# A change to a kernel

A Trainium2 kernel in Tile. Each change is traced through the code before it is run; then its result is given, and at the end why.

## The inputs

From the reference program:

~~~python
D_MODEL = 1024
BATCH = 1
SEQ = 1024
DEPTH = 1
N_META = 16
HEAD_DIM = 64
MIX_WIDTH = D_MODEL
W_A = MIX_WIDTH // 2
W_B = MIX_WIDTH - W_A
N_HEADS_A = W_A // HEAD_DIM
N_HEADS_B = W_B // HEAD_DIM
CONV_A_WIDTH = 3
CONV_B_WIDTH = 31
IN_PROJ_WIDTH = 3 * W_A + 2 * W_B
D_FF = ((8 * D_MODEL // 3 + 255) // 256) * 256
RMS_EPS = 1e-6
LN_EPS = 1e-5
kernel_name = "hybrid_shortconv_conformer_block"
_drawn_inputs = setup_inputs
def setup_inputs(seed: int = 0) -> dict:
    key = jax.random.key(seed)
    ks = jax.random.split(key, 20)
    f32 = jnp.float32
    def nrm(k, shape, scale):
        return jax.random.normal(k, shape, f32) * scale
    def gain(k, n):
        return jnp.ones((DEPTH, n), f32) + 0.05 * jax.random.normal(k, (DEPTH, n), f32)
    return {
        "x": jax.random.normal(ks[0], (BATCH, SEQ, D_MODEL), f32),
        "meta_tokens": nrm(ks[1], (N_META, D_MODEL), 1.0),
        "pre_mix_norm": gain(ks[2], D_MODEL),
        "w_in": nrm(ks[3], (DEPTH, D_MODEL, IN_PROJ_WIDTH), D_MODEL ** -0.5),
        "conv_a_w": nrm(ks[4], (DEPTH, CONV_A_WIDTH, W_A), CONV_A_WIDTH ** -0.5),
        "conv_b_w": nrm(ks[5], (DEPTH, CONV_B_WIDTH, W_B), CONV_B_WIDTH ** -0.5),
        "conv_b_bias": nrm(ks[6], (DEPTH, W_B), 0.02),
        "ln_b_gain": gain(ks[7], W_B),
        "ln_b_bias": nrm(ks[8], (DEPTH, W_B), 0.02),
        "w_out": nrm(ks[9], (DEPTH, MIX_WIDTH, D_MODEL), MIX_WIDTH ** -0.5),
        "post_mix_norm": gain(ks[10], D_MODEL),
        "pre_ffn_norm": gain(ks[11], D_MODEL),
        "w_gate": nrm(ks[12], (DEPTH, D_MODEL, D_FF), D_MODEL ** -0.5),
        "w_up": nrm(ks[13], (DEPTH, D_MODEL, D_FF), D_MODEL ** -0.5),
        "w_down": nrm(ks[14], (DEPTH, D_FF, D_MODEL), D_FF ** -0.5),
        "post_ffn_norm": gain(ks[15], D_MODEL),
    }
def setup_inputs(seed=0):
    import zlib
    import numpy as np
    out = dict(_drawn_inputs(seed))
    spreads = {}
    factors = {'conv_b_bias': 3.372, 'ln_b_bias': 6.503}
    for name, (base, spread) in spreads.items():
        noise = np.random.default_rng([zlib.crc32(name.encode()), seed]).standard_normal(out[name].shape)
        drawn = base * np.exp(spread * noise) if base else spread * noise
        out[name] = __import__('jax').numpy.asarray(drawn.astype(out[name].dtype))
    for name, factor in factors.items():
        out[name] = (out[name] * factor).astype(out[name].dtype)
    return out
~~~

## The kernel

This version passes the check below. Parts that the changes do not touch are left out, as marked.

~~~python
from contextlib import ExitStack
import concourse.bass as bass
import concourse.tile as tile
from concourse import mybir
from concourse.masks import make_identity
from concourse._compat import with_exitstack
F32 = mybir.dt.float32
F32R = mybir.dt.float32r
I32 = mybir.dt.int32
AF = mybir.ActivationFunctionType
ALU = mybir.AluOpType
PSUM = bass.MemoryType.PSUM
P = 128
D = 1024
SEQ = 1024
META = 16
PAD = 4
TT = PAD + META + SEQ
T3 = TT // 3
CA = 3
CB = 31
TC = SEQ + CA - 1
C3 = TC // 3
G0 = CB - 1 - META - PAD
DFF = 2816
KD = D // P
NF = DFF // P
NP = NF // 2
HALF = SEQ // 2
RMS_EPS = 1e-6
LN_EPS = 1e-5
MAGIC = 1597463007.0
RSCALE = -1.0 / 8192.0
LOW = 2000
HEAD = (1, 6, 7, 7)
O_MIX = 0
O_CA = O_MIX + KD
O_CB = O_CA + 4 * CA
O_CBB = O_CB + 4 * CB
O_LG = O_CBB + 4
O_LB = O_LG + 4
NPAR = O_LB + 4
@with_exitstack
def hybrid_block(ctx: ExitStack, tc: tile.TileContext, xT, x, w_in, w_out, w_gate, w_up, w_down, par, g_post, g_ffn, g_out, out):
    nc = tc.nc
    const = ctx.enter_context(tc.tile_pool(name="const", bufs=1))
    dram = ctx.enter_context(tc.tile_pool(name="dram", bufs=1, space=bass.MemoryType.DRAM))
    wp = ctx.enter_context(tc.tile_pool(name="wp", bufs=3))
    xg = ctx.enter_context(tc.tile_pool(name="xg", bufs=8))
    sm = ctx.enter_context(tc.tile_pool(name="sm", bufs=2))
    tp = ctx.enter_context(tc.tile_pool(name="tp", bufs=5))
    pa = ExitStack()
    aux = pa.enter_context(tc.tile_pool(name="aux", bufs=2, space=PSUM))
    ident = const.tile([P, P], F32, name="ident")
    make_identity(nc, ident)
    pw = aux.tile([P, 512], F32, tag="a", name="warm")
    for i in range(12):
        nc.tensor.matmul(pw[:, :P], ident, ident, start=True, stop=True)
    ones = const.tile([P, P], F32, name="ones")
    nc.vector.memset(ones, 1.0 / 512.0)
    pr = const.tile([P, NPAR], F32, name="pr")
    def big(name, dt=F32R, pool=None):
        return (pool or xg).tile([P, 2 * TT if pool is None else 4 * HALF], dt, tag="x", name=name)
    def blocks(t):
        return t[:, : 4 * HALF].rearrange("p (a b) -> p a b", a=4)
    def load_unit(src, name):
        ws = wp.tile([P, D], F32, tag="ws", name=f"ws_{name}", bufs=3)
        nc.sync.dma_start(ws, src)
        return ws
    def split_unit(ws, name, eng=None):
        wh = wp.tile([P, D], F32R, tag="wh", name=f"wh_{name}")
        wl = wp.tile([P, D], F32R, tag="wl", name=f"wl_{name}")
        nc.scalar.copy(wh, ws)
        (eng or nc.gpsimd).tensor_tensor(wl, ws, wh.bitcast(F32), op=ALU.subtract)
        return wh, wl
    def unit(src, name, eng=None):
        return split_unit(load_unit(src, name), name, eng)
    def mm3(o, lh, ll, rh, rl, start, stop, again=False):
        nc.tensor.matmul(o, lh, rh, start=start, stop=False, skip_group_check=again)
        nc.tensor.matmul(o, lh, rl, start=False, stop=False, skip_group_check=again)
        nc.tensor.matmul(o, ll, rh, start=False, stop=stop, skip_group_check=again)
    def rsqrt_n(ss, inv_n, eps, n, name, more=None):
        v = sm.tile([P, 16], F32, tag="v", name=f"v_{name}")
        b = sm.tile([P, 16], I32, tag="b", name=f"b_{name}")
        s = sm.tile([P, 16], F32, tag="s", name=f"s_{name}")
        t = sm.tile([P, 16], F32, tag="tt", name=f"t_{name}")
        v, b, s, t = v[:, :n], b[:, :n], s[:, :n], t[:, :n]
        nc.vector.tensor_scalar(v, ss, inv_n, eps, op0=ALU.mult, op1=ALU.add)
        if more is not None:
            nc.vector.tensor_scalar(v, more, inv_n, v, op0=ALU.mult, op1=ALU.add)
        nc.vector.tensor_scalar(b, v.bitcast(I32), 1, None, op0=ALU.logical_shift_right)
        nc.vector.tensor_scalar(s.bitcast(I32), b, -1.0, MAGIC, op0=ALU.mult, op1=ALU.add)
        for k in (3.0, 12.0, 768.0):
            if n == 1:
                nc.vector.tensor_scalar(t, s, v, s, op0=ALU.mult, op1=ALU.mult)
            else:
                nc.vector.tensor_tensor(t, s, s, op=ALU.mult)
                nc.vector.tensor_tensor(t, t, v, op=ALU.mult)
            nc.vector.scalar_tensor_tensor(s, t, k, s, op0=ALU.subtract, op1=ALU.mult)
        return s
    p1 = ExitStack()
    ya = ExitStack()
    yap = ya.enter_context(tc.tile_pool(name="yap", bufs=8, side="right"))
    gp = p1.enter_context(tc.tile_pool(name="gp", bufs=4))
    ct = p1.enter_context(tc.tile_pool(name="ct", bufs=2))
    ps1 = p1.enter_context(tc.tile_pool(name="ps1", bufs=2, space=PSUM))
    def units_in(m):
        return w_in[m]
    M_B, M_C, M_H, M_V, M_G = 0, 4, 8, 12, 16
# ... lines 110 to 116 left out
    def load_x(k):
        t = tp.tile([P, TT], F32, tag="t", name=f"xs{k}")[:, PAD:]
        nc.sync.dma_start(t, xT[k])
        return t
    w0 = {}
    for n in ("g0", "v0"):
        w0[n] = [wp.tile([P, D], dt, tag=tag, name=f"{tag}_in_{n}", bufs=3) for dt, tag in ((F32, "ws"), (F32R, "wh"), (F32R, "wl"))]
    def load_w0(n, m, c):
        nc.sync.dma_start(w0[n][0][:, c], units_in(m)[:, c])
    def split_w0(n, c):
        ws, wh, wl = w0[n]
        nc.scalar.copy(wh[:, c], ws[:, c])
        nc.vector.tensor_tensor(wl[:, c], ws[:, c], wh[:, c].bitcast(F32), op=ALU.subtract)
    sa = [gp.tile([P, G0 + TT], F32, tag="g", name=f"sa{j}")[:, G0 + PAD :] for j in range(2)]
    def split_x(k):
        h, l, t = xh[k][:, PAD:], xl[k][:, PAD:], xs[k]
        g = pr[:, O_MIX + k : O_MIX + k + 1]
        nc.scalar.activation(h, t, AF.Copy, scale=g)
        nc.vector.scalar_tensor_tensor(l, t, g, h.bitcast(F32), op0=ALU.mult, op1=ALU.subtract)
    def square_x(k):
        t = xs[k]
        if k < 2:
            nc.scalar.activation(sa[k], t, AF.Square)
        else:
            nc.scalar.activation(t, t, AF.Square)
            j = int(k in (3, 5))
            (nc.vector, nc.gpsimd)[j].tensor_tensor(sa[j], sa[j], t, op=ALU.add)
# ... lines 144 to 160 left out
    pg0 = ps1.tile([P, 3, 512], F32, tag="p", name="p_g0")
    pv0 = ps1.tile([P, 3, 512], F32, tag="p", name="p_v0")
    def mm_k(p, w, k, t0, n, parts):
        ks = slice(k * P, (k + 1) * P)
        for j in range(parts):
            ts_ = slice(t0 + j * n, t0 + (j + 1) * n)
            mm3(p[:, j, :n], w[0][:, ks], w[1][:, ks], xh[k][:, ts_], xl[k][:, ts_], k == 0, k == KD - 1)
# ... lines 168 to 170 left out
    NT = SEQ // P
    ss = aux.tile([P, 512], F32, tag="a", name="ss_x")
# ... lines 173 to 176 left out
    sx = sm.tile([P, 16], F32, tag="sx", name="sx")
# ... lines 178 to 181 left out
    rB = gp.tile([P, TT], F32, tag="rB", name="rB", bufs=1)
    nc.gpsimd.memset(rB[:, :PAD], 0.0)
    for i0, i1 in ((NT, NT + 1), (0, 4), (4, 8)):
        pb = aux.tile([P, 512], F32, tag="a", name=f"pb_x{i0}")
# ... lines 186 to 191 left out
    r2 = gp.tile([P, TT], F32, tag="r2", name="r2", bufs=1)
# ... lines 193 to 195 left out
    def glu(a, pgt, pvt, first):
        sg = tp.tile([P, TT], F32, tag="t", name=f"sg{a}")
        sg3 = sg.rearrange("p (a b) -> p a b", a=3)
        if first:
            nc.scalar.copy(sg3, pgt[:, :, :T3])
            vs = tp.tile([P, TT], F32, tag="t", name=f"vs{a}")
# ... lines 202 to 207 left out
        gt = gp.tile([P, G0 + TT], F32, tag="g", name=f"g{a}")
# ... lines 209 to 214 left out
    z = [gp.tile([P, SEQ], F32, tag="z", name=f"z{a}") for a in range(4)]
    wb = lambda a, j: pr[:, O_CB + a * CB + j : O_CB + a * CB + j + 1]
    def conv_head(a):
        nc.scalar.activation(z[a], gpad[a][:, 0:SEQ], AF.Identity, scale=wb(a, 0), bias=pr[:, O_CBB + a : O_CBB + a + 1])
        for j in range(1, HEAD[a]):
            t = ct.tile([P, SEQ], F32, tag="ct", name=f"ct{a}{j}")
            nc.scalar.activation(t, gpad[a][:, j : j + SEQ], AF.Copy, scale=wb(a, j))
            nc.gpsimd.tensor_tensor(z[a], z[a], t, op=ALU.add)
    def conv_tail(pieces, psum=True):
        if psum:
            acc = [aux.tile([P, 512], F32, tag="a", name=f"acc{a}{hf}") for a, hf in pieces]
# ... lines 226 to 237 left out
    def chunk_sum(t, src):
        nc.vector.tensor_tensor(t, src(0), src(1), op=ALU.add)
        nc.vector.tensor_tensor(t, t, src(2), op=ALU.add)
        nc.vector.tensor_tensor(t, t, src(3), op=ALU.add)
        return t
    def spread(col, name):
        pb = aux.tile([P, 512], F32, tag="a", name=f"pb_{name}")
        for i in range(4):
            nc.tensor.transpose(pb[:, i * P : (i + 1) * P], col[:, i : i + 1].broadcast_to([P, P]), ident)
        return pb
    def layer_norm(hf):
        hs = slice(hf * HALF, (hf + 1) * HALF)
        zs = chunk_sum(ct.tile([P, SEQ], F32, tag="ct", name=f"zs{hf}")[:, :HALF], lambda a: z[a][:, hs])
        pm = aux.tile([P, 512], F32, tag="a", name=f"pm{hf}")
        nc.tensor.matmul(pm, ones, zs, start=True, stop=True)
        sq = [ct.tile([P, SEQ], F32, tag="ct", name=f"sq{hf}{i}") for i in range(2)]
# ... lines 254 to 257 left out
        pst = aux.tile([P, 512], F32, tag="a", name=f"pst{hf}")
        for i in range(4):
            nc.tensor.matmul(pst[:, i : i + 1], vs[:, i * P : (i + 1) * P], ones[:, :1], start=True, stop=True)
        var = sm.tile([P, 16], F32, tag="var", name=f"var{hf}")
# ... lines 262 to 276 left out
    def later():
        return tc.high_priority(offset=-LOW)
# ... lines 279 to 281 left out
    def proj(m, name, t0, n, parts):
        w = unit(units_in(m), name)
        p = ps1.tile([P, 3, 512], F32, tag="p", name=f"p_{name}")
        for k in range(KD):
            mm_k(p, w, k, t0, n, parts)
        return p
    def background(a):
        with later():
            conv_head(a)
            if a == 1:
                conv_tail([(0, 0), (0, 1)])
            elif a == 2:
                conv_tail([(1, 0), (2, 0)])
            elif a == 3:
                conv_tail([(3, 0), (1, 1)])
    for a in range(1, 4):
        pgt = proj(M_G + a, f"in_g{a}", 0, T3, 3)
        glu(a, pgt, lambda: proj(M_V + a, f"in_v{a}", 0, T3, 3), False)
        background(a)
    T0 = PAD + META
    rC = r2[:, T0 - CA + 1 :]
    rS = rB[:, T0:]
    for a in range(4):
        pc = proj(M_C + a, f"in_c{a}", T0 - CA + 1, C3, 3)
        cs = tp.tile([P, TT], F32, tag="t", name=f"cs{a}")[:, :TC]
        cs3 = cs.rearrange("p (a b) -> p a b", a=3)
        nc.scalar.copy(cs3, pc[:, :, :C3])
        nc.gpsimd.tensor_tensor(cs, cs, rC, op=ALU.mult)
        ph = proj(M_H + a, f"in_h{a}", T0 - CA + 1, C3, 3)
        nc.vector.tensor_tensor(cs3, ph[:, :, :C3], cs3, op=ALU.mult)
        wa = lambda j: pr[:, O_CA + a * CA + j : O_CA + a * CA + j + 1]
        cv = tp.tile([P, TT], F32, tag="t", name=f"cv{a}")[:, :SEQ]
        nc.scalar.activation(cv, cs[:, 0:SEQ], AF.Copy, scale=wa(0))
        for j in range(1, CA):
            u = tp.tile([P, TT], F32, tag="t", name=f"u{a}{j}")[:, :SEQ]
            nc.scalar.activation(u, cs[:, j : j + SEQ], AF.Copy, scale=wa(j))
            nc.gpsimd.tensor_tensor(cv, cv, u, op=ALU.add)
        nc.gpsimd.tensor_tensor(cv, cv, rS, op=ALU.mult)
        pb = proj(M_B + a, f"in_b{a}", T0, HALF, 2)
        cv2 = cv.rearrange("p (a b) -> p a b", a=2)
        nc.vector.tensor_tensor(cv2, pb[:, 0:2, :], cv2, op=ALU.mult)
        h = yap.tile([P, SEQ], F32R, tag="y", name=f"yh{a}")
        l = yap.tile([P, SEQ], F32R, tag="y", name=f"yl{a}")
        nc.scalar.copy(h, cv)
        nc.vector.tensor_tensor(l, cv, h.bitcast(F32), op=ALU.subtract)
        yh[a], yl[a] = h, l
        if a == 1:
            layer_norm(0)
            with later():
                conv_tail([(2, 1), (3, 1)], psum=False)
    gB = {}
    for name, src in (("post", g_post), ("ffn", g_ffn)):
        t = tp.tile([P, TT], F32, tag="t", name=f"gB_{name}")[:, :D]
        nc.scalar.dma_start(t, src.broadcast_to([P, D]))
        nc.scalar.mul(t, t, RSCALE)
        gB[name] = t
    layer_norm(1)
    p1.close()
    bp = ctx.enter_context(tc.tile_pool(name="bp", bufs=2))
    p2 = ExitStack()
    hp = p2.enter_context(tc.tile_pool(name="hp", bufs=4))
    ps2 = pa.enter_context(tc.tile_pool(name="ps2", bufs=6, space=PSUM))
    jp = ya.enter_context(tc.tile_pool(name="jp", bufs=2))
    hd = [dram.tile([P, D], F32, tag=f"hd{i}", name=f"hd{i}") for i in range(KD)]
    def leave_psum(i, p):
        jk = jp.tile([P, D], F32, tag="jk", name=f"jk{i}")
        s1 = sm.tile([P, 16], F32, tag="s1", name=f"s1_{i}", bufs=3)
        for q in range(2):
            d = slice(q * 512, (q + 1) * 512)
            sq = jp.tile([P, 512], F32, tag="sq", name=f"sq{i}{q}")
            nc.scalar.activation(sq, p[q], AF.Square, accum_out=s1[:, q : q + 1])
            nc.vector.tensor_tensor(jk[:, d], p[q], gB["post"][:, d], op=ALU.mult)
        return jk, s1
    def post_mix(i, jk, s1):
        h = hp.tile([P, D], F32, tag="h", name=f"h{i}")
        nc.sync.dma_start(h, x[i * P : (i + 1) * P, :])
        r1 = rsqrt_n(s1[:, 0:1], 1.0 / D, RMS_EPS, 1, f"pm{i}", s1[:, 1:2])
        nc.vector.scalar_tensor_tensor(h, jk, r1, h, op0=ALU.mult, op1=ALU.add)
        nc.sync.dma_start(hd[i], h)
        return h
    raw = {}
    def ffn_norm(i, h):
        n = tp.tile([P, TT], F32, tag="t", name=f"hn{i}")[:, :D]
        s2 = sm.tile([P, 16], F32, tag="s2", name=f"s2_{i}")
        nc.scalar.activation(n, h, AF.Square, accum_out=s2[:, 0:1])
        r2 = rsqrt_n(s2[:, 0:1], 1.0 / D, RMS_EPS, 1, f"pf{i}")
        nc.vector.scalar_tensor_tensor(n, h, r2, gB["ffn"], op0=ALU.mult, op1=ALU.mult)
        return n
    def residual_x(i):
        h = hp.tile([P, D], F32, tag="h", name=f"h{i}")
        nc.sync.dma_start(h, x[i * P : (i + 1) * P, :])
        return h
    def norm_two(grp, left, hs):
        v = sm.tile([P, 16], F32, tag="s2", name="late1")
        for q, i in enumerate(grp):
            nc.vector.tensor_tensor(v[:, q : q + 1], left[i][1][:, 0:1], left[i][1][:, 1:2], op=ALU.add)
        r = rsqrt_n(v[:, :2], 1.0 / D, RMS_EPS, 2, "pml")
        v2 = sm.tile([P, 16], F32, tag="s2", name="late2")
        n = {}
        for q, i in enumerate(grp):
            nc.vector.scalar_tensor_tensor(hs[i], left[i][0], r[:, q : q + 1], hs[i], op0=ALU.mult, op1=ALU.add)
            n[i] = tp.tile([P, TT], F32, tag="t", name=f"hn{i}")[:, :D]
            nc.scalar.activation(n[i], hs[i], AF.Square, accum_out=v2[:, q : q + 1])
            nc.sync.dma_start(hd[i], hs[i])
        r = rsqrt_n(v2[:, :2], 1.0 / D, RMS_EPS, 2, "pfl")
        for q, i in enumerate(grp):
            nc.vector.scalar_tensor_tensor(n[i], hs[i], r[:, q : q + 1], gB["ffn"], op0=ALU.mult, op1=ALU.mult)
        return n
    def turn(i, n):
        c = slice((i % 4) * P, (i % 4 + 1) * P)
        for q in range(2):
            pt = aux.tile([P, 512], F32, tag="a", name=f"pt{i}_{q}")
            for k in range(4):
                nc.tensor.transpose(pt[:, k * P : (k + 1) * P], n[:, (4 * q + k) * P : (4 * q + k + 1) * P], ident)
            p4 = pt.rearrange("p (a b) -> p a b", a=4)
            nc.scalar.copy(raw[q, i // 4][:, :, c], p4)
            if (q, i // 4) == (0, 0):
                nc.vector.tensor_copy(B11[0][:, :, c], p4)
                nc.vector.tensor_tensor(B11[1][:, :, c], p4, B11[0][:, :, c].bitcast(F32), op=ALU.subtract)
    B11 = [blocks(big(f"B11{j}", pool=bp)) for j in "hl"]
    for q, t in ((0, 0), (1, 1), (0, 1), (1, 0)):
        raw[q, t] = blocks(big(f"raw{q}{t}", F32))
    for grp in ((0, 1, 2), (3, 4, 5), (6, 7)):
        pm = {i: [ps2.tile([P, 512], F32, tag="p", name=f"po{i}{q}") for q in range(2)] for i in grp}
        for k in range(KD):
            w = unit(w_out[k], f"o{grp[0]}_{k}")
            for i in grp:
                c = slice(i * P, (i + 1) * P)
                for q in range(2):
                    d = slice(q * 512, (q + 1) * 512)
                    mm3(pm[i][q], yh[k][:, c], yl[k][:, c], w[0][:, d], w[1][:, d], k == 0, k == KD - 1)
        left = {i: leave_psum(i, pm[i]) for i in grp}
        if grp[-1] < KD - 1:
            for i in grp:
                turn(i, ffn_norm(i, post_mix(i, *left[i])))
    st = psf = None
    def bank(name):
        return (psf or ps2).tile([P, 512], F32, tag="p", name=name)
    def piece(name):
        return st.tile([P, 512], F32, tag="s", name=name)
    def add(o, a, b, eng=None):
        (eng or nc.vector).tensor_tensor(o, a, b, op=ALU.add)
    def sub(o, a, b, eng=None):
        (eng or nc.vector).tensor_tensor(o, a, b, op=ALU.subtract)
    def mul(o, a, b, eng=None):
        (eng or nc.vector).tensor_tensor(o, a, b, op=ALU.mult)
    n_ops = [0]
    def operand(src, name):
        t = wp.tile([P, 2, 512], F32R, tag=("wh", "wl")[n_ops[0] % 2], name=f"op_{name}")
        n_ops[0] += 1
        nc.scalar.copy(t[:, 0, :], src)
        sub(t[:, 1, :], src, t[:, 0, :].bitcast(F32))
        return t
    def split_big(src, name, pools):
        o = [blocks(big(f"{name}{j}", pool=p)) for j, p in zip("hl", pools)]
        for h in range(2):
            s = slice(2 * h, 2 * h + 2)
            nc.scalar.copy(o[0][:, s, :], src[:, s, :])
            sub(o[1][:, s, :], src[:, s, :], o[0][:, s, :].bitcast(F32))
        return o
    def halves(f, o, a, b):
        for h in range(2):
            s = slice(2 * h, 2 * h + 2)
            f(o[:, s, :], a[:, s, :], b[:, s, :])
    names = ("A11", "A12", "A22", "S1", "S2", "S3", "S4")
    gd = {n: [dram.tile([P, 512], F32, tag=f"gd{n}_{j}", name=f"gd{n}_{j}") for j in range(NP)] for n in names}
    class Pair:
        def __init__(self, j):
            self.j, self.u, self.pb, self.v = j, {}, {}, {}
            if j >= 2:
                for i in range(2):
                    self.load(i)
        def load(self, i):
            j = self.j
            for m, src in enumerate((w_gate, w_up)):
                if (m + i) % 2 if j >= 2 else i == 1 or (m, j) == (0, 0):
                    t = tp.tile([P, TT], F32, tag="t", name=f"u{j}{m}{i}")[:, :D]
                else:
                    t = wp.tile([P, D], F32, tag="ws", name=f"u{j}{m}{i}")
                nc.sync.dma_start(t, src[i * NP + j])
                self.u[m, i] = t
        def a_side(self, n, m):
            a11, a12 = self.u[m, 0][:, :512], self.u[m, 0][:, 512:]
            if n not in (1, 2):
                a21, a22 = self.u[m, 1][:, :512], self.u[m, 1][:, 512:]
            if n == 1:
                s = a11
            elif n == 6:
                s1 = self.v["S1", m] = piece(f"S1{self.j}{m}")
                add(s1, a21, a22)
                sub(a21, a11, a21)
                sub(a11, s1, a11)
                s = a11
            elif n == 2:
                s = a12
            elif n == 5:
                s = self.v["S1", m]
            elif n == 7:
                s = a21
            elif n == 3:
                sub(a12, a12, a11)
                s = a12
            else:
                s = a22
            return operand(s, f"{n}_{self.j}{m}")
        def product(self, n, ops):
            where = {1: "x1", 2: "x1", 6: "y1", 5: "y2", 7: "x2", 4: "x2", 3: "y3"}[n]
            for m in range(2):
                if n not in (2, 4):
                    self.pb[where, m] = bank(f"{where}{self.j}{m}")
                p = self.pb[where, m]
                for k in range(4):
                    ks = slice(k * P, (k + 1) * P)
                    mm3(p, ops[m][:, 0, ks], ops[m][:, 1, ks], X[n][0][:, k, :], X[n][1][:, k, :], n not in (2, 4) and k == 0, k == 3, n in (2, 4))
            return lambda: [self.leave(n, m, self.pb[where, m]) for m in range(2)]
        def leave(self, n, m, p):
            v, j = self.v, self.j
            if n == 1:
                v["U2", m] = piece(f"U2{j}{m}")
                nc.scalar.copy(v["U2", m], p)
            elif n == 6:
                add(v["U2", m], p, v["U2", m])
            elif n == 2:
                if m == 0:
                    v["G11"] = piece(f"G11{j}")
                    nc.scalar.activation(v["G11"], p, AF.Silu)
                else:
                    mul(v["G11"], p, v["G11"])
                    self.store("A11", v["G11"])
            elif n == 5:
                v["U4", m] = piece(f"U4{j}{m}")
                add(v["U4", m], p, v["U2", m])
            elif n == 7:
                v["C22", m] = piece(f"C22{j}{m}")
                add(v["C22", m], p, v["U4", m])
                self.glu("C22", m)
            elif n == 3:
                add(v["U4", m], p, v["U4", m])
                self.glu("U4", m)
            else:
                add(v["U2", m], p, v["U2", m])
                self.glu("U2", m)
                if m == 1:
                    self.sums()
        def glu(self, c, m):
            v = self.v
            if m == 0:
                nc.scalar.activation(v[c, 0], v[c, 0], AF.Silu)
            else:
                mul(v[c, 0], v[c, 0], v[c, 1], nc.gpsimd)
        def store(self, name, t):
            nc.sync.dma_start(gd[name][self.j], t)
        def sums(self):
            v = self.v
            g11, g12, g21, g22 = v["G11"], v["U2", 0], v["U4", 0], v["C22", 0]
            self.store("A12", g12)
            self.store("A22", g22)
            s1 = piece(f"GS1{self.j}")
            add(s1, g21, g22, nc.gpsimd)
            self.store("S1", s1)
            sub(g21, g11, g21, nc.gpsimd)
            self.store("S3", g21)
            s2 = piece(f"GS2{self.j}")
            sub(s2, s1, g11, nc.gpsimd)
            self.store("S2", s2)
            s4 = piece(f"GS4{self.j}")
            sub(s4, g12, s2, nc.gpsimd)
            self.store("S4", s4)
    X = {1: B11}
    r11, r21, r12, r22 = raw[0, 0], raw[1, 0], raw[0, 1], raw[1, 1]
    def tsums(i):
        c = slice(i * P, (i + 1) * P)
        sub(r11[:, :, c], r12[:, :, c], r11[:, :, c])
        sub(T2r[:, :, c], r22[:, :, c], r11[:, :, c])
    def split_lo(o, src):
        for h in range(2):
            s = slice(2 * h, 2 * h + 2)
            sub(o[1][:, s, :], src[:, s, :], o[0][:, s, :].bitcast(F32))
    def pair(name, pools):
        return [blocks(big(f"{name}{j}", pool=p)) for j, p in zip("hl", pools)]
    def copy_hi(o, src):
        for h in range(2):
            s = slice(2 * h, 2 * h + 2)
            nc.scalar.copy(o[0][:, s, :], src[:, s, :])
    order = [(j, n) for n in (1, 2) for j in range(2)] + [(j, n) for j in range(2) for n in (6, 5, 7, 3, 4)]
    order += [(j, n) for j in range(2, NP) for n in (1, 6, 2, 5, 7, 3, 4)]
    pairs = {}
    def a_side(s):
        if s >= len(order):
            return
        j, n = order[s]
        if j + 1 < NP and (n == 1 and j >= 2 or n == 6 and j == 1):
            pairs[j + 1] = Pair(j + 1)
        made[s] = [pairs[j].a_side(n, m) for m in range(2)]
    made = {}
    LEAD = 2
    order_ = ExitStack()
    order_.enter_context(tc.manual_schedule())
    late_h = {i: residual_x(i) for i in grp}
    pairs = {0: Pair(0), 1: Pair(1)}
    pairs[0].load(0)
    pairs[1].load(0)
    a_side(0)
    late = norm_two(grp, left, late_h)
    pairs[0].load(1)
    del late_h, left
    ya.close()
    p2.close()
    rp = ctx.enter_context(tc.tile_pool(name="rp", bufs=5, side="right", reuse_waits="tile"))
    st = ctx.enter_context(tc.tile_pool(name="st", bufs=13, reuse_waits="tile"))
    psf = None
    X[2] = pair("B21", (None, None))
    copy_hi(X[2], r21)
    for h in range(2):
        sub(X[2][1][:, 2 * h : 2 * h + 2, :], r21[:, 2 * h : 2 * h + 2, :], X[2][0][:, 2 * h : 2 * h + 2, :].bitcast(F32), nc.gpsimd)
    T2r = blocks(big("T2r", F32))
    a_side(1)
    tsums(0)
    tsums(1)
    last = None
    def t2():
        X[6] = pair("T2", (rp, rp))
        copy_hi(X[6], T2r)
        split_lo(X[6], T2r)
    def t1():
        X[5] = pair("T1", (None, rp))
        copy_hi(X[5], r11)
        split_lo(X[5], r11)
    def t3():
        halves(sub, r12, r22, r12)
        X[7] = pair("T3", (rp, rp))
        copy_hi(X[7], r12)
        split_lo(X[7], r12)
    def b22():
        X[3] = pair("B22", (None, None))
        copy_hi(X[3], r22)
        split_lo(X[3], r22)
    def t4():
        halves(sub, r21, r21, T2r)
        X[4] = pair("T4", (None, None))
        copy_hi(X[4], r21)
        split_lo(X[4], r21)
    extra = {1: t2, 2: t1, 3: t3, 4: b22, 5: t4}
    for s, (j, n) in enumerate(order):
        if s == 2:
            pa.close()
            psf = ctx.enter_context(tc.tile_pool(name="psf", bufs=8, space=PSUM, reuse_waits="tile"))
        done = pairs[j].product(n, made.pop(s))
        if s < 2:
            turn(6 + s, late.pop(6 + s))
            tsums(2 + s)
        if last:
            last()
        if s == 2:
            pairs[1].load(1)
        if s in extra:
            extra[s]()
        a_side(s + LEAD)
        last = done
    gO = tp.tile([P, TT], F32, tag="t", name="gB_out")[:, :D]
    nc.scalar.dma_start(gO, g_out.broadcast_to([P, D]))
    nc.scalar.mul(gO, gO, RSCALE)
    hold = {n: blocks(big(n, F32, p)) for n, p in (("E1", rp), ("E5", rp), ("D11", None), ("D22", None))}
    E1, E5, D11, D22 = (hold[n] for n in ("E1", "E5", "D11", "D22"))
    QX = [bank(f"qx{i}") for i in range(4)]
    QY = [bank(f"qy{i}") for i in range(4)]
    ssq = [[sm.tile([P, 16], F32, tag="sp", name=f"sp{t}{dh}", bufs=4) for dh in range(2)] for t in range(2)]
    def squares(i, dh, src):
        jk = piece(f"jo{i}{dh}")
        nc.scalar.activation(jk, src, AF.Square, accum_out=ssq[i // 4][dh][:, i % 4 : i % 4 + 1])
    hr = {}
    def residual(ti):
        hr[ti] = tp.tile([P, TT], F32, tag="t", name=f"hr{ti}")[:, :D]
        nc.sync.dma_start(hr[ti], hd[ti])
    def scale(ti, r, parts, q, both=False):
        y, dq = parts[q], slice(q * 512, (q + 1) * 512)
        if q == 1 and not both:
            nc.scalar.activation(y, y, AF.Copy, scale=r)
            add(y, y, hr[ti][:, dq], nc.gpsimd)
        else:
            nc.vector.scalar_tensor_tensor(y, y, r, hr[ti][:, dq], op0=ALU.mult, op1=ALU.add)
        return lambda eng: eng.dma_start(out[ti * P : (ti + 1) * P, dq], y)
    work, made, loads = [], {}, {}
    def down(n, an, bside, banks, begin, leave, held=2):
        for j in range(NP - held):
            work.append([n, j, an, bside, [(banks[i], i, j, begin and j == 0, False, not begin, None) for i in range(4)]])
        for j in range(NP - held, NP - 1):
            work.append([n, j, an, bside, []])
        work.append([n, NP - 1, an, bside, [(banks[i], i, j, False, j == NP - 1, not begin, leave) for i in range(4) for j in range(NP - held, NP)]])
    def load(s):
        if s < len(work):
            n, j, an = work[s][:3]
            if s < 3:
                loads[s] = wp.tile([P, D], F32, tag="ws", name=f"a{n}_{j}")[:, :512]
            elif s < 6:
                loads[s] = tp.tile([P, TT], F32, tag="t", name=f"a{n}_{j}")[:, :512]
            else:
                loads[s] = piece(f"a{n}_{j}")
            nc.sync.dma_start(loads[s], gd[an][j])
    ready = {}
    def bsum(s):
        if s < len(work):
            ready[s] = work[s][3](work[s][1])
    def sides(s):
        bsum(s + 1)
        if s < len(work):
            n, j, an = work[s][:3]
            made[n, j] = operand(loads.pop(s), f"da{n}_{j}"), operand(ready.pop(s), f"db{n}_{j}")
    AHEAD = 6
    def run():
        bsum(0)
        for s in range(LEAD):
            sides(s)
        last()
        todo = []
        for s, (n, _, _, _, mms) in enumerate(work):
            for bank_, i, j, b, e, again, leave in mms:
                c = slice(i * P, (i + 1) * P)
                oa, ob = made[n, j]
                mm3(bank_, oa[:, 0, c], oa[:, 1, c], ob[:, 0, :], ob[:, 1, :], b, e, again)
                if e:
                    todo.append(lambda f=leave, i=i, b=bank_: f(i, b))
            load(s + AHEAD)
            sides(s + LEAD)
            if n == 3 and s % NP == 0:
                for ti in range(4):
                    residual(ti)
            if mms and not mms[-1][4]:
                for f in todo[:2]:
                    f()
                todo = todo[2:] + after
                after.clear()
        order_.close()
        for f in todo:
            f()
    after = []
    g0, g1 = gO[:, :512], gO[:, 512:]
    def in_place(f, o, a, b):
        def made(j):
            f(wd[j][o], wd[j][a], wd[j][b])
            return wd[j][o]
        return made
    def leave5(i, p):
        nc.scalar.copy(E5[:, i, :], p)
    def leave1(i, p):
        nc.scalar.copy(E1[:, i, :], p)
    def leave2(i, p):
        squares(i, 0, p)
        mul(D11[:, i, :], p, g0)
    def leave6(i, p):
        add(E1[:, i, :], p, E1[:, i, :])
        sub(E5[:, i, :], E1[:, i, :], E5[:, i, :], nc.gpsimd)
    def leave7(i, p):
        t = D22[:, i, :]
        add(t, p, E1[:, i, :])
        squares(4 + i, 1, t)
        mul(t, t, g1, nc.gpsimd)
    def finish3():
        tot = sm.tile([P, 16], F32, tag="tot", name="tot0")
        add(tot[:, :4], ssq[0][0][:, :4], ssq[0][1][:, :4])
        r = rsqrt_n(tot[:, :4], 1.0 / D, RMS_EPS, 4, "out0")
        def one(ti):
            parts = (D11[:, ti, :], E1[:, ti, :])
            st_ = [scale(ti, r[:, ti : ti + 1], parts, q) for q in range(2)]
            after.append(lambda: [f(nc.sync) for f in st_] + [residual(4 + ti)])
        return [lambda ti=ti: one(ti) for ti in range(4)]
    def leave3(i, p):
        t = E1[:, i, :]
        add(t, p, t)
        squares(i, 1, t)
        mul(t, t, g1, nc.gpsimd)
        if i == 3:
            after.append(lambda: after.extend(finish3()))
    def leave4(i, p):
        t = E5[:, i, :]
        add(t, p, t)
        squares(4 + i, 0, t)
        mul(t, t, g0, nc.gpsimd)
        a, b = (ssq[1][dh][:, i : i + 1] for dh in range(2))
        r = rsqrt_n(a, 1.0 / D, RMS_EPS, 1, f"out{4 + i}", b)
        for q in range(2):
            scale(4 + i, r, (t, D22[:, i, :]), q, i == 3)(nc.sync)
    down(1, "A11", lambda j: wd[j][0], QX, True, leave1)
    down(5, "S1", in_place(sub, 0, 1, 0), QY, True, leave5)
    down(2, "A12", lambda j: wd[j][2], QX, False, leave2)
    down(6, "S2", in_place(sub, 0, 3, 0), QY, False, leave6)
    down(7, "S3", in_place(sub, 1, 3, 1), QX, True, leave7)
    down(3, "S4", lambda j: wd[j][3], QY, True, leave3)
    down(4, "A22", in_place(lambda o, a, b: sub(o, a, b, nc.gpsimd), 2, 2, 0), QX, False, leave4, 3)
    wd = []
    for j in range(NP):
        t = big(f"wd{j}", F32, {0: bp, 1: bp, 2: rp, 3: rp, 10: rp}.get(j))[:, : 2 * D].rearrange("p (a b) -> p a b", a=4)
        nc.sync.dma_start(t, w_down[j].rearrange("p a (b c) -> p (a b) c", b=2))
        wd.append([t[:, i, :] for i in range(4)])
        if j in (1, 3, 5):
            load(j - 1)
            load(j)
    run()
_OUT = (1, SEQ, D)
def kernel(**inputs):
# ... lines 782 to 785 left out
    def cols(v, n):
        v = v.reshape(-1, n, P)
        return np.transpose(v, (2, 1, 0)).reshape(P, -1)
# ... lines 789 to 801 left out
    def units(w, n):
        return w.reshape(KD, P, n, P).transpose(2, 1, 0, 3).reshape(n, P, D)
    arrays = {
# ... lines 805 to 809 left out
        "w_up_u": units(a["w_up"][0], NF),
        "w_down_u": a["w_down"][0].reshape(2, NP, P, D).transpose(1, 2, 0, 3),
        "par": par,
        "g_post": a["post_mix_norm"],
# ... lines 814 to 816 left out
    arrays = {k: np.ascontiguousarray(v) for k, v in arrays.items()}
    nc = bacc.Bacc("TRN2", target_bir_lowering=False, num_devices=1)
    args = [nc.dram_tensor(k, v.shape, mybir.dt.from_np(v.dtype), kind="ExternalInput").ap() for k, v in arrays.items()]
    args.append(nc.dram_tensor("out", (SEQ, D), F32, kind="ExternalOutput").ap())
# ... lines 821 to 825 left out
~~~

## The check

Each version is built for the chip and then run in the instruction-level simulator with its race detector on. The run must end, and the outputs must be finite and agree with the reference within bounds. A version can fail by a data race, a semaphore race, a deadlock, NaN or inf, wrong values, a read of memory that it has not written, or a refusal by the build. The simulator fills memory that was never written with NaN and refuses most reads of bytes that still belong to an earlier tile. Tile gives a tile its slot at its first write; tiles of one tag take their slots in the order in which the code first writes them, while other ready work may be reordered; a deadlock over slots is found when the kernel is built.

## Change 1, to the kernel above

~~~diff
--- before.py
+++ after.py
@@ -444,7 +444,7 @@
             s = slice(2 * h, 2 * h + 2)
             f(o[:, s, :], a[:, s, :], b[:, s, :])
     names = ("A11", "A12", "A22", "S1", "S2", "S3", "S4")
-    gd = {n: [dram.tile([P, 512], F32, tag=f"gd{n}_{j}", name=f"gd{n}_{j}") for j in range(NP)] for n in names}
+    gd = {n: [dram.tile([P, 2, 512], F32R, tag=f"gd{n}_{j}", name=f"gd{n}_{j}") for j in range(NP)] for n in names}
     class Pair:
         def __init__(self, j):
             self.j, self.u, self.pb, self.v = j, {}, {}, {}
@@ -454,7 +454,7 @@
         def load(self, i):
             j = self.j
             for m, src in enumerate((w_gate, w_up)):
-                if (m + i) % 2 if j >= 2 else i == 1 or (m, j) == (0, 0):
+                if i == 1 or (m, j % 2) == (0, 0):
                     t = tp.tile([P, TT], F32, tag="t", name=f"u{j}{m}{i}")[:, :D]
                 else:
                     t = wp.tile([P, D], F32, tag="ws", name=f"u{j}{m}{i}")
@@ -507,7 +507,6 @@
                     nc.scalar.activation(v["G11"], p, AF.Silu)
                 else:
                     mul(v["G11"], p, v["G11"])
-                    self.store("A11", v["G11"])
             elif n == 5:
                 v["U4", m] = piece(f"U4{j}{m}")
                 add(v["U4", m], p, v["U2", m])
@@ -529,24 +528,28 @@
                 nc.scalar.activation(v[c, 0], v[c, 0], AF.Silu)
             else:
                 mul(v[c, 0], v[c, 0], v[c, 1], nc.gpsimd)
-        def store(self, name, t):
-            nc.sync.dma_start(gd[name][self.j], t)
+        def split(self, *names):
+            for name in names:
+                t, o = self.v.pop(name), gd[name][self.j]
+                hi = HI[0][:, n_hi[0] % 4, :]
+                n_hi[0] += 1
+                nc.scalar.copy(hi, t)
+                sub(t.bitcast(F32R), t, hi.bitcast(F32))
+                nc.sync.dma_start(o[:, 0, :].bitcast(F32), hi.bitcast(F32))
+                nc.sync.dma_start(o[:, 1, :].bitcast(F32), t)
         def sums(self):
             v = self.v
-            g11, g12, g21, g22 = v["G11"], v["U2", 0], v["U4", 0], v["C22", 0]
-            self.store("A12", g12)
-            self.store("A22", g22)
-            s1 = piece(f"GS1{self.j}")
-            add(s1, g21, g22, nc.gpsimd)
-            self.store("S1", s1)
-            sub(g21, g11, g21, nc.gpsimd)
-            self.store("S3", g21)
-            s2 = piece(f"GS2{self.j}")
-            sub(s2, s1, g11, nc.gpsimd)
-            self.store("S2", s2)
-            s4 = piece(f"GS4{self.j}")
-            sub(s4, g12, s2, nc.gpsimd)
-            self.store("S4", s4)
+            v["A11"], v["A12"], v["S3"], v["A22"] = v["G11"], v["U2", 0], v["U4", 0], v["C22", 0]
+            v["S1"] = piece(f"GS1{self.j}")
+            add(v["S1"], v["S3"], v["A22"], nc.gpsimd)
+            sub(v["S3"], v["A11"], v["S3"], nc.gpsimd)
+            v["S2"] = piece(f"GS2{self.j}")
+            sub(v["S2"], v["S1"], v["A11"], nc.gpsimd)
+            v["S4"] = piece(f"GS4{self.j}")
+            sub(v["S4"], v["A12"], v["S2"], nc.gpsimd)
+            for k in [k for k in v if k not in names]:
+                del v[k]
+    n_hi = [0]
     X = {1: B11}
     r11, r21, r12, r22 = raw[0, 0], raw[1, 0], raw[0, 1], raw[1, 1]
     def tsums(i):
@@ -609,11 +612,11 @@
         split_lo(X[5], r11)
     def t3():
         halves(sub, r12, r22, r12)
-        X[7] = pair("T3", (rp, rp))
+        X[7] = pair("T3", (rp, None))
         copy_hi(X[7], r12)
         split_lo(X[7], r12)
     def b22():
-        X[3] = pair("B22", (None, None))
+        X[3] = pair("B22", (rp, None))
         copy_hi(X[3], r22)
         split_lo(X[3], r22)
     def t4():
@@ -621,6 +624,9 @@
         X[4] = pair("T4", (None, None))
         copy_hi(X[4], r21)
         split_lo(X[4], r21)
+        HI.append(blocks(big("HI")))
+    HI = []
+    splits = ({5: ("A22", "S3", "S1"), 7: ("A11", "S2"), 3: ("A12",), 4: ("S4",)}, {6: ("A22", "S3", "S1"), 2: ("A11", "S2"), 5: ("A12",), 7: ("S4",)})
     extra = {1: t2, 2: t1, 3: t3, 4: b22, 5: t4}
     for s, (j, n) in enumerate(order):
         if s == 2:
@@ -637,12 +643,19 @@
         if s in extra:
             extra[s]()
         a_side(s + LEAD)
+        pairs[j - 1].split(*splits[j > 1].get(n, ())) if j else None
         last = done
+    def split_rest(k):
+        pairs[NP - 1].split(*((), ("A11",), ("A12", "S1"), ("S2",), ("A22",), ("S3", "S4"))[k])
     gO = tp.tile([P, TT], F32, tag="t", name="gB_out")[:, :D]
     nc.scalar.dma_start(gO, g_out.broadcast_to([P, D]))
     nc.scalar.mul(gO, gO, RSCALE)
-    hold = {n: blocks(big(n, F32, p)) for n, p in (("E1", rp), ("E5", rp), ("D11", None), ("D22", None))}
-    E1, E5, D11, D22 = (hold[n] for n in ("E1", "E5", "D11", "D22"))
+    g0, g1 = gO[:, :512], gO[:, 512:]
+    hold = {}
+    def keep(n, pool):
+        if n not in hold:
+            hold[n] = blocks(big(n, F32, pool))
+        return hold[n]
     QX = [bank(f"qx{i}") for i in range(4)]
     QY = [bank(f"qy{i}") for i in range(4)]
     ssq = [[sm.tile([P, 16], F32, tag="sp", name=f"sp{t}{dh}", bufs=4) for dh in range(2)] for t in range(2)]
@@ -653,31 +666,25 @@
     def residual(ti):
         hr[ti] = tp.tile([P, TT], F32, tag="t", name=f"hr{ti}")[:, :D]
         nc.sync.dma_start(hr[ti], hd[ti])
-    def scale(ti, r, parts, q, both=False):
-        y, dq = parts[q], slice(q * 512, (q + 1) * 512)
-        if q == 1 and not both:
-            nc.scalar.activation(y, y, AF.Copy, scale=r)
-            add(y, y, hr[ti][:, dq], nc.gpsimd)
-        else:
+    def scale(ti, r, parts):
+        for q, y in enumerate(parts):
+            dq = slice(q * 512, (q + 1) * 512)
             nc.vector.scalar_tensor_tensor(y, y, r, hr[ti][:, dq], op0=ALU.mult, op1=ALU.add)
-        return lambda eng: eng.dma_start(out[ti * P : (ti + 1) * P, dq], y)
-    work, made, loads = [], {}, {}
+            nc.sync.dma_start(out[ti * P : (ti + 1) * P, dq], y)
+    work, loads, made = [], {}, {}
     def down(n, an, bside, banks, begin, leave, held=2):
         for j in range(NP - held):
             work.append([n, j, an, bside, [(banks[i], i, j, begin and j == 0, False, not begin, None) for i in range(4)]])
         for j in range(NP - held, NP - 1):
             work.append([n, j, an, bside, []])
         work.append([n, NP - 1, an, bside, [(banks[i], i, j, False, j == NP - 1, not begin, leave) for i in range(4) for j in range(NP - held, NP)]])
+    AHEAD = 4
     def load(s):
         if s < len(work):
             n, j, an = work[s][:3]
-            if s < 3:
-                loads[s] = wp.tile([P, D], F32, tag="ws", name=f"a{n}_{j}")[:, :512]
-            elif s < 6:
-                loads[s] = tp.tile([P, TT], F32, tag="t", name=f"a{n}_{j}")[:, :512]
-            else:
-                loads[s] = piece(f"a{n}_{j}")
-            nc.sync.dma_start(loads[s], gd[an][j])
+            tag = "wl" if n == 4 and j >= 9 else ("ws", "wh")[s // 3 % 2]
+            loads[n, j] = wp.tile([P, 2, 512], F32R, tag=tag, name=f"a{n}_{j}")
+            nc.gpsimd.dma_start(loads[n, j], gd[an][j])
     ready = {}
     def bsum(s):
         if s < len(work):
@@ -685,95 +692,128 @@
     def sides(s):
         bsum(s + 1)
         if s < len(work):
-            n, j, an = work[s][:3]
-            made[n, j] = operand(loads.pop(s), f"da{n}_{j}"), operand(ready.pop(s), f"db{n}_{j}")
-    AHEAD = 6
+            n, j = work[s][:2]
+            b = ready.pop(s)
+            if n == 4 and j >= NP - 6:
+                k = j - NP + 6
+                if k % 2 == 0:
+                    late_b.append(blocks(big(f"db{n}_{j}", pool=(bp, bp, rp)[k // 2])))
+                t = late_b[-1][:, k % 2 * 2 : k % 2 * 2 + 2, :]
+            else:
+                t = wp.tile([P, 2, 512], F32R, tag="wl", name=f"db{n}_{j}")
+            nc.scalar.copy(t[:, 0, :], b)
+            sub(t[:, 1, :], b, t[:, 0, :].bitcast(F32))
+            made[n, j] = t
+    late_b = []
     def run():
         bsum(0)
         for s in range(LEAD):
             sides(s)
         last()
         todo = []
-        for s, (n, _, _, _, mms) in enumerate(work):
+        for s, (n, j_, _, _, mms) in enumerate(work):
             for bank_, i, j, b, e, again, leave in mms:
                 c = slice(i * P, (i + 1) * P)
-                oa, ob = made[n, j]
+                oa, ob = loads[n, j], made[n, j]
                 mm3(bank_, oa[:, 0, c], oa[:, 1, c], ob[:, 0, :], ob[:, 1, :], b, e, again)
-                if e:
+                if e and leave:
                     todo.append(lambda f=leave, i=i, b=bank_: f(i, b))
             load(s + AHEAD)
             sides(s + LEAD)
-            if n == 3 and s % NP == 0:
-                for ti in range(4):
-                    residual(ti)
-            if mms and not mms[-1][4]:
+            if 0 < s < 6:
+                split_rest(s)
+            if n == 3:
+                if j_ == 0:
+                    for ti in range(4):
+                        residual(ti)
+                sub(wd[j_][2], wd[j_][2], wd[j_][0])
+            if mms and not mms[-1][4] or n == 4 and j_ < NP - 1:
                 for f in todo[:2]:
                     f()
-                todo = todo[2:] + after
-                after.clear()
-        order_.close()
+                todo = todo[2:]
+                if after and not todo:
+                    todo = after[:]
+                    after.clear()
         for f in todo:
             f()
+        finish4()
+        order_.close()
     after = []
-    g0, g1 = gO[:, :512], gO[:, 512:]
     def in_place(f, o, a, b):
         def made(j):
             f(wd[j][o], wd[j][a], wd[j][b])
             return wd[j][o]
         return made
     def leave5(i, p):
-        nc.scalar.copy(E5[:, i, :], p)
+        nc.scalar.copy(keep("E5", rp)[:, i, :], p)
     def leave1(i, p):
-        nc.scalar.copy(E1[:, i, :], p)
+        nc.scalar.copy(keep("E1", rp)[:, i, :], p)
     def leave2(i, p):
         squares(i, 0, p)
-        mul(D11[:, i, :], p, g0)
+        mul(keep("D11", None)[:, i, :], p, g0)
     def leave6(i, p):
+        E1, E5 = hold["E1"], hold["E5"]
         add(E1[:, i, :], p, E1[:, i, :])
-        sub(E5[:, i, :], E1[:, i, :], E5[:, i, :], nc.gpsimd)
+        sub(E5[:, i, :], E1[:, i, :], E5[:, i, :])
     def leave7(i, p):
-        t = D22[:, i, :]
-        add(t, p, E1[:, i, :])
+        t = keep("D22", None)[:, i, :]
+        add(t, p, hold["E1"][:, i, :])
         squares(4 + i, 1, t)
-        mul(t, t, g1, nc.gpsimd)
+        mul(t, t, g1)
     def finish3():
         tot = sm.tile([P, 16], F32, tag="tot", name="tot0")
         add(tot[:, :4], ssq[0][0][:, :4], ssq[0][1][:, :4])
         r = rsqrt_n(tot[:, :4], 1.0 / D, RMS_EPS, 4, "out0")
         def one(ti):
-            parts = (D11[:, ti, :], E1[:, ti, :])
-            st_ = [scale(ti, r[:, ti : ti + 1], parts, q) for q in range(2)]
-            after.append(lambda: [f(nc.sync) for f in st_] + [residual(4 + ti)])
-        return [lambda ti=ti: one(ti) for ti in range(4)]
+            scale(ti, r[:, ti : ti + 1], (hold["D11"][:, ti, :], hold["E1"][:, ti, :]))
+        after.extend([lambda ti=ti: one(ti) for ti in range(4)])
     def leave3(i, p):
-        t = E1[:, i, :]
+        t = hold["E1"][:, i, :]
         add(t, p, t)
         squares(i, 1, t)
-        mul(t, t, g1, nc.gpsimd)
+        mul(t, t, g1)
         if i == 3:
-            after.append(lambda: after.extend(finish3()))
+            after.append(finish3)
     def leave4(i, p):
-        t = E5[:, i, :]
+        t = hold["E5"][:, i, :]
         add(t, p, t)
         squares(4 + i, 0, t)
-        mul(t, t, g0, nc.gpsimd)
-        a, b = (ssq[1][dh][:, i : i + 1] for dh in range(2))
-        r = rsqrt_n(a, 1.0 / D, RMS_EPS, 1, f"out{4 + i}", b)
-        for q in range(2):
-            scale(4 + i, r, (t, D22[:, i, :]), q, i == 3)(nc.sync)
+        mul(t, t, g0)
+    def finish4():
+        for ti in range(4, 8):
+            residual(ti)
+        def root(a, b):
+            c = slice(a, b)
+            tot = sm.tile([P, 16], F32, tag="tot", name=f"tot{a + 1}")
+            add(tot[:, : b - a], ssq[1][0][:, c], ssq[1][1][:, c])
+            r = rsqrt_n(tot[:, : b - a], 1.0 / D, RMS_EPS, b - a, f"out{4 + a}")
+            return {4 + i: r[:, i - a : i - a + 1] for i in range(a, b)}
+        def rows(ti):
+            scale(ti, r[ti], (hold["E5"][:, ti - 4, :], hold["D22"][:, ti - 4, :]))
+        leave4(0, QX[0])
+        leave4(1, QX[1])
+        r = root(0, 2)
+        rows(4)
+        leave4(2, QX[2])
+        r.update(root(2, 3))
+        leave4(3, QX[3])
+        rows(5)
+        r.update(root(3, 4))
+        rows(7)
+        rows(6)
     down(1, "A11", lambda j: wd[j][0], QX, True, leave1)
     down(5, "S1", in_place(sub, 0, 1, 0), QY, True, leave5)
     down(2, "A12", lambda j: wd[j][2], QX, False, leave2)
     down(6, "S2", in_place(sub, 0, 3, 0), QY, False, leave6)
     down(7, "S3", in_place(sub, 1, 3, 1), QX, True, leave7)
     down(3, "S4", lambda j: wd[j][3], QY, True, leave3)
-    down(4, "A22", in_place(lambda o, a, b: sub(o, a, b, nc.gpsimd), 2, 2, 0), QX, False, leave4, 3)
+    down(4, "A22", lambda j: wd[j][2], QX, False, None, 6)
     wd = []
     for j in range(NP):
         t = big(f"wd{j}", F32, {0: bp, 1: bp, 2: rp, 3: rp, 10: rp}.get(j))[:, : 2 * D].rearrange("p (a b) -> p a b", a=4)
         nc.sync.dma_start(t, w_down[j].rearrange("p a (b c) -> p (a b) c", b=2))
         wd.append([t[:, i, :] for i in range(4)])
-        if j in (1, 3, 5):
+        if j in (1, 3):
             load(j - 1)
             load(j)
     run()
~~~

### Trace

1. Hunks in order.
- `gd`: DRAM tiles become `[P, 2, 512]` F32R.
- `Pair.load`: new choice between tags "t" and "ws".
- `store("A11")` is removed from `leave`.
- `store` becomes `split` (ring `HI[0]`, in-place low half, two sync DMAs); `sums` only computes.
- `t3`, `b22`: pools become (rp, xg).
- `t4` allocates `HI` in xg; `splits` table.
- The gate/up loop calls `split`; `split_rest`; E1, E5, D11, D22 become lazy through `keep`.
- `scale` is all VectorE and stores at once; `AHEAD = 4`; `load` uses tags "ws", "wh", "wl", F32R, on `nc.gpsimd`.
- `sides` makes only the B operand; `late_b` in bp, bp, rp; `run` changes its queue; `finish4`.
- The leaves move from GpSimd to VectorE; product 4 holds 6; early loads at j in (1, 3).

2. Does `split` find its names and `HI`? NP = 11. `order`: s 0-3 are n = 1, 2 for j = 0, 1; s 4-8 are j = 0; s 9-13 are j = 1 with n = 6, 5, 7, 3, 4. `HI` is appended at s = 5. `sums` of pair 0 runs in `last()` at s = 9; its splits come at s = 10-13 (keys 5, 7, 3, 4). `sums` of pair 1 runs at s = 14, and its splits at s = 15-18 (keys 6, 2, 5, 7). Pair 10: `last()` opens `run`, and `split_rest(1..5)` covers all seven names. `sums` keeps only keys in `names`. All sums are written in program order before any in-place split. Names and order hold.

3. Are the `gd` reads after the writes? Loads 0-3 read A11 of j = 0-3. For j = 10: A11 is work 10, loaded at s = 6, split at s = 1; S1 is work 21, split at s = 2; the rest are later still. Each is a DRAM tile with tracked writes. Closed.

4. DMA dtypes. The Trainium skill, "DMA: Bandwidth & Descriptors", states that a float32r destination always casts and needs the GpSimd queue. `load` uses `nc.gpsimd.dma_start`; in the stores both sides are F32. Both are legal. `sub(t.bitcast(F32R), t, hi.bitcast(F32))` runs on VectorE with SBUF operands from partition 0.

5. Tag "t" (5 slots). Live at s = 2: `gB["post"]` is done, `gB["ffn"]` and the `late` tiles are done after s = 1. Pair 0 holds u000, u001, u011; pair 1 holds u101, u111: 5. The condition for j < 2 is unchanged. Pair 2 is made in `a_side(9)` at s = 7 and takes u200, u201, u211. u000 is last read by `a_side(7)` at s = 5 through its operand. u001 and u011 are last read by `a_side(8)` at s = 6. Three slots are free. Pair 3 is made in `a_side(14)` at s = 12 and takes two "t" tiles; pair 1's were last read in `a_side(13)` at s = 11. Pair 4 is made in `a_side(21)` at s = 19 and takes three; pair 2 ended in `a_side(20)` at s = 18. The count never passes 5.

6. Tag "ws" (3 slots) in that loop. Even pairs take one (u_j10), odd pairs two. Two adjacent pairs need 3. It fits exactly, with the same release order as step 5.

7. xg (8) and rp (5). At s = 1 xg holds four raw, X2 twice, T2r: 7. t1 adds T1h: 8, and r11 is freed; rp has T2h, T2l, T1l. t3: T3h in rp (4), T3l in xg (8), r12 freed. b22: rp 5, B22l xg 8, r22 freed: 7. t4: T4h makes 8. T4l needs a ninth while `split_lo` reads r21 and T4h. Live are r21, X2h, X2l, T2r, T1h, T3l, B22l, T4h, but T2r's last read is `halves(sub, r21, r21, T2r)`, before T4h. So T4h makes 7, T4l 8, r21 is freed, and HI takes the eighth.

8. Down phase, xg. wd 4-9 take six xg slots as the X tiles end; HI lives until `split_rest(5)`. T1h, T3l, B22l, X2h, X2l, T4h, T4l are seven. D11 is first written at s = 33 and takes one; D22 at s = 55 takes HI's slot: 6 + 2 = 8. rp: wd2, wd3, wd10, E1, E5 = 5. The wd DMAs on the sync queue wait on pair-10 matmuls already issued. The last product's operands were made earlier. No cycle.

9. `late_b`. Product 4 is work 66-76. k = 0 (j = 5, `sides(71)` at s = 69) needs a bp slot: wd0's last read is `sides(66)`. k = 2 at s = 71 needs wd1, last read in `sides(67)`. k = 4 at s = 73 needs rp: wd2 and wd3 ended in `sides(68)` and `sides(69)`. Slices of `k % 2 * 2` give `[P, 2, 512]`. All three find slots.

10. Is B of product 4 formed before it is read? `sub(wd[j_][2], wd[j_][2], wd[j_][0])` runs at s = 55 + j_. `sides(66)` runs at s = 64 and reads wd[0][2], changed at s = 55; j = 10 is changed at s = 65 and read at s = 74. Product 2's reads of wd[j][2] ended at s = 30, and wd[j][0] got its last update in product 6. The value matches the earlier `in_place(2, 2, 0)`.

11. A-operand slots, held = 2. Tags go in threes: "ws" for s // 3 even. `load(s + 4)` reuses the slot of load s − 2. In a plain trip this was read at s − 2. With holding, loads of j = 9 are read one trip late, at s − 1, still before. Product 4: work 71-76 are all read at s = 76. Tags: 66-68 "ws", 69-71 "wh", 72-74 "ws", 75-76 "wl". Load 72 at s = 68 reuses 66, load 74 at s = 70 reuses 68; 71 stays in "wh". "wl": B operands of work 68, 69, 70 are made at s = 66-68. Load 75 at s = 71 and load 76 at s = 72 reuse slots read by s = 70. No cycle. Tag "ws" now holds 4 KiB F32R tiles without `bufs=3`, and the pool's value is 3.

12. "wl" for B operands with LEAD = 2. At s = 9 (no matmuls) operands 9 and 10 are live and `sides(11)` takes the third. At s = 10, `sides(12)` follows the matmuls that free 9 and 10. Three slots suffice. At the start, loads 0-2 take "ws" after u of pair 10 ends, and load 3 takes "wh" after pair 10's operand.

13. Deferred leaves. Leaves queued at the end of a product run two per trip, at the next two trips, after that trip's matmuls on the other bank set. Product 7 (QX, start) begins at s = 44; leave2 ran at s = 33-34. Product 4 accumulates on QX from s = 66 onto product 7's sum, with leave7 at s = 55-56. leave3 runs at s = 66-67; `todo` is then empty, so `finish3` is queued and runs at s = 68. It extends `after` with four lambdas, moved at once, and run at s = 69-70. E1 rows are stored there.

14. Tag "t" at the end. gO plus hr0-3 is 5. `finish4` loads hr4-7 after hr0-3 were read at s = 69-70. Free.

15. `finish4`. `root(0, 2)` reads `ssq[1][0][:, 0:2]`, written by `leave4(0)` and `leave4(1)`; `ssq[1][1]` comes from leave7. Tag "s" has 2 slots: r(0,2) serves rows 4 and 5; `root(2, 3)` takes the second; `root(3, 4)` reuses the first after `rows(5)`. `rows(6)` reads the second, still live. Closed by the placing of `rows(5)` before `r.update(root(3, 4))`.

16. st (13 slots). Pair j − 1 leaves seven pieces. During pair j: U2 twice at the n = 6 trip (9), S1 twice already made at the n = 4 trip before, while `sums` adds three: four kept, two S1, three sums, two U2 = 11. Three are split at n = 6, and later growth of G11, U4, C22 follows further splits. For j = 1, U2 twice and G11 exist early: 7 + 3 + 2 = 12 at s = 9; U2 of m = 1 of pair 0 is freed. Three are split at s = 10. It stays within 13.

17. Numerics. hi plus lo rounded to F32R is what `operand` produced; the cast on load rounds values already rounded. The HI ring's reuse after four splits is a tracked write after the DMA read.

18. Weighing. No traced fault. The tightest places are the exact fits of "t", "ws", xg and rp under `manual_schedule`, each closed by a last read earlier in program order. The riskiest new access is the load of `gd[...][10]`, closed by `if 0 < s < 6: split_rest(s)`. The residual risks are a slot deadlock and a build refusal on the bitcast F32R write. A pass is expected.

Verdict before the run: it passes the check (chance of passing: 66 in 100).

### Result

The version passed the check. It also gave the right result on a Trainium2 chip.

## Why change 1 passed

A near version deadlocked:

~~~text
DeadlockException: Deadlock detected!
Tile u311_3904 (needed by I-3905, InstDMACopy from kernel.py::461) is waiting for a slot of tag 'ws' of pool 'wp' (bufs=3); all of that tag's slots are held by u200_3675, u211_3681, u300_3898.
If the tiles on a line above must be live at the same time, raise bufs= for their tag or give some of them another tag.
  line 863, in kernel: with tile.TileContext(nc, schedule_with_timeline_sim=True) as tc:
~~~

From that version to this one (the hunks that bear on the fault; 8 others are left out):

~~~diff
--- before.py
+++ after.py
@@ -455,5 +455,5 @@
             j = self.j
             for m, src in enumerate((w_gate, w_up)):
-                if (m + i) % 2 if j >= 2 else i == 1 or (m, j) == (0, 0):
+                if i == 1 or (m, j % 2) == (0, 0):
                     t = tp.tile([P, TT], F32, tag="t", name=f"u{j}{m}{i}")[:, :D]
                 else:
@@ -532,10 +532,10 @@
             for name in names:
                 t, o = self.v.pop(name), gd[name][self.j]
-                hi = HI[:, n_hi[0] % 4, :]
+                hi = HI[0][:, n_hi[0] % 4, :]
                 n_hi[0] += 1
                 nc.scalar.copy(hi, t)
                 sub(t.bitcast(F32R), t, hi.bitcast(F32))
-                nc.sync.dma_start(o[:, 0, :], hi.bitcast(F32))
-                nc.sync.dma_start(o[:, 1, :], t)
+                nc.sync.dma_start(o[:, 0, :].bitcast(F32), hi.bitcast(F32))
+                nc.sync.dma_start(o[:, 1, :].bitcast(F32), t)
         def sums(self):
             v = self.v
~~~

It holds because a pair's loads never wait for the pair before it. With `if i == 1 or (m, j % 2) == (0, 0):` an even pair takes one "ws" and three "t" tiles, an odd pair two of each. Adjacent pairs need 3 "ws" and 5 "t" slots, exactly what the pools have. Pair 3 loads at s = 12 into slots that pair 1 freed by s = 11. The rule comes from the code and the message.

The near version kept `(m + i) % 2`, which puts two tiles of each pair from j = 2 on in "ws". u200, u211 and u300 hold the three slots and u311 waits, as the message says. u200 is last read in `a_side(19)` at s = 17.

The message does not name the rest of the cycle; likely it is `split`. Its stores at s = 12 queue on `nc.sync` behind u311. The S1 split at s = 15 reuses that block (`n_hi[0] % 4`, counts 5 and 9 by this version's `splits` table; the near version's is not printed), so its `nc.scalar.copy` waits for the store, ahead of the ScalarE copies of `a_side(19)`.

The original kernel has that condition too, but no `HI` ring. Its delayed stores likely only kept `st` pieces longer. The near version with only this line changed: not run.

The trace in hindsight. Steps 5 and 6 decided it: their counts of 5 "t" and 3 "ws" and their release trips recount correctly. Step 18 named the `gd[...][10]` load as riskiest and did not tie the slot fit to the stores of `split` on the sync queue.

Step 16 is false in "7 + 3 + 2 = 12 at s = 9": pair 1's two S1 pieces are last read in `a_side(10)` at s = 8, so the count is 10.

Step 17's "values already rounded" was a guess for the low half written through `t.bitcast(F32R)`. The build settles the slot deadlock and the bitcast refusal; the chip run settles the values.

To carry over. When, under `manual_schedule`, a change makes a compute engine wait for a store (a small ring such as `HI`), check every load queued before that store on the same queue: its tag must already have a free slot, counted over the two pairs that are live together, or one whose last reader does not queue behind that wait.
